# A change to a kernel

A Trainium2 kernel in raw Bass. Each change is traced through the code before it is run; then its result is given, and at the end why.

## The inputs

From the reference program:

~~~python
D_MODEL = 1024
BATCH = 1
SEQ = 512
DEPTH = 2
MLA_HEADS = 8
MLA_NOPE = 64
MLA_ROPE = 32
MLA_V = 64
Q_LORA = 256
KV_LORA = 256
DIFF_HEADS = 4
DIFF_D = 64
D_FF = 4 * D_MODEL
MLA_WIDTH = MLA_HEADS * MLA_V
DIFF_WIDTH = DIFF_HEADS * 2 * DIFF_D
D_MIX = MLA_WIDTH + DIFF_WIDTH
OFF_CQ = 0
OFF_CKV = OFF_CQ + Q_LORA
OFF_KR = OFF_CKV + KV_LORA
OFF_DQ = OFF_KR + MLA_ROPE
OFF_DK = OFF_DQ + DIFF_HEADS * 2 * DIFF_D
OFF_DV = OFF_DK + DIFF_HEADS * 2 * DIFF_D
P_IN = OFF_DV + DIFF_HEADS * 2 * DIFF_D
Q_BLOCK = 128
ROPE_THETA = 10000.0
EPS = 1e-6
SUBLN_EPS = 1e-5
kernel_name = "hybrid_mla_diffattn_alibi_encoder"
_drawn_inputs = setup_inputs
def setup_inputs(seed: int = 0) -> dict:
    key = jax.random.key(seed)
    ks = jax.random.split(key, 18)
    f32 = jnp.float32
    L = DEPTH
    def w(k, shape, fan_in):
        return jax.random.normal(k, shape, f32) * (fan_in ** -0.5)
    def gain(k, shape):
        return 1.0 + 0.01 * jax.random.normal(k, shape, f32)
    return {
        "x": jax.random.normal(ks[0], (BATCH, SEQ, D_MODEL), f32),
        "w_in": w(ks[1], (L, D_MODEL, P_IN), D_MODEL),
        "g_mix": gain(ks[2], (L, D_MODEL)),
        "g_q": gain(ks[3], (L, Q_LORA)),
        "g_kv": gain(ks[4], (L, KV_LORA)),
        "w_uq": w(ks[5], (L, Q_LORA, MLA_HEADS * (MLA_NOPE + MLA_ROPE)), Q_LORA),
        "w_ukv": w(ks[6], (L, KV_LORA, MLA_HEADS * (MLA_NOPE + MLA_V)), KV_LORA),
        "lam_q1": 0.1 * jax.random.normal(ks[7], (L, DIFF_D), f32),
        "lam_k1": 0.1 * jax.random.normal(ks[8], (L, DIFF_D), f32),
        "lam_q2": 0.1 * jax.random.normal(ks[9], (L, DIFF_D), f32),
        "lam_k2": 0.1 * jax.random.normal(ks[10], (L, DIFF_D), f32),
        "g_sub": gain(ks[11], (L, 2 * DIFF_D)),
        "w_out": w(ks[12], (L, D_MIX, D_MODEL), D_MIX),
        "g_mlp": gain(ks[13], (L, D_MODEL)),
        "w_up": w(ks[14], (L, D_MODEL, D_FF), D_MODEL),
        "w_down": w(ks[15], (L, D_FF, D_MODEL), D_FF),
        "g_final": gain(ks[16], (D_MODEL,)),
    }
def setup_inputs(seed=0):
    import zlib
    import numpy as np
    out = dict(_drawn_inputs(seed))
    spreads = {}
    factors = {'g_mix': 5.301,
     'g_q': 8.0,
     'g_kv': 8.0,
     'lam_q2': 4.606,
     'g_sub': 26.975,
     'g_mlp': 5.051,
     'g_final': 32.244}
    for name, (base, spread) in spreads.items():
        noise = np.random.default_rng([zlib.crc32(name.encode()), seed]).standard_normal(out[name].shape)
        drawn = base * np.exp(spread * noise) if base else spread * noise
        out[name] = __import__('jax').numpy.asarray(drawn.astype(out[name].dtype))
    for name, factor in factors.items():
        out[name] = (out[name] * factor).astype(out[name].dtype)
    return out
~~~

## The kernel

This version passes the check below. Parts that the changes do not touch are left out, as marked.

~~~python
import math
from contextlib import ExitStack
import concourse.bass as bass
from concourse import mybir
F32 = mybir.dt.float32
F32R = mybir.dt.float32r
ALU = mybir.AluOpType
ACT = mybir.ActivationFunctionType
AX_X = mybir.AxisListType.X
P = 128
SEQ, D_MODEL, DEPTH = 512, 1024, 2
KD = D_MODEL // P
TT = SEQ // P
MLA_HEADS, NOPE, ROPE, MLA_V = 8, 64, 32, 64
LORA = 256
KC = LORA // P
DIFF_HEADS, DIFF_D = 4, 64
D_FF = 4 * D_MODEL
QK = NOPE + ROPE
DIFF_W = DIFF_HEADS * 2 * DIFF_D
OFF_CQ, OFF_CKV, OFF_KR = 0, LORA, 2 * LORA
OFF_DQ = OFF_KR + ROPE
OFF_DK = OFF_DQ + DIFF_W
OFF_DV = OFF_DK + DIFF_W
P_IN = OFF_DV + DIFF_W
EPS, SUBLN_EPS = 1e-6, 1e-5
ROPE_THETA = 10000.0
FC = 4
CHUNKS = D_FF // (FC * P)
BLK = 1024
NEGD = SEQ + (TT - 1) * P
C_TABQ, C_TABK, C_NEGD = 0, SEQ, 2 * SEQ
C_SIGN = C_NEGD + NEGD
C_INIT = C_SIGN + DEPTH
C_GSC = C_INIT + DEPTH
C_W = C_GSC + DEPTH
G_MIX, G_MLP = 0, DEPTH * KD
G_FINAL = 2 * DEPTH * KD
G_Q = G_FINAL + KD
G_KV = G_Q + DEPTH * KC
G_SUB = G_KV + DEPTH * KC
G_ROWS = G_SUB + DEPTH
SLOPES = [2.0 ** (-8.0 * (h + 1) / DIFF_HEADS) for h in range(DIFF_HEADS)]
DSTEPS = DIFF_HEADS * TT
MSTEPS = MLA_HEADS * TT
STEPS = DSTEPS + MSTEPS
LATENT_USES = ["cq0", "cq1", "ckv0", "ckv1", "kr"]
HEAD_USES = [f"{d}{g}" for g in range(DIFF_HEADS) for d in ("dk", "dq")]
FIRST_USES = HEAD_USES[:4]
def fillers():
    fill = {n: [] for n in range(STEPS)}
    for g in range(2, DIFF_HEADS):
        n = TT * (g - 2)
        for use in (f"dk{g}", f"dq{g}"):
            fill[n].append((use, range(0, KD // 2)))
            fill[n + 1].append((use, range(KD // 2, KD)))
            n += 2
    for n, use in enumerate(("q0", "kp0", "v0", "v1", "v2", "q1", "v3")):
        fill[2 * TT + 1 + n].append((use, range(KC)))
    for hd in range(MLA_HEADS - 2):
        n = DSTEPS + 1 + TT * hd
        if hd % 2 == 0:
            fill[n + 2].append((f"kp{hd // 2 + 1}", range(KC)))
        fill[n].append((f"q{hd + 2}", range(KC)))
    for j, (a, b) in enumerate(OUTD_STEPS):
        fill[a].append((f"outd{j}", range(0, 2)))
        fill[b].append((f"outd{j}", range(2, TT)))
    return fill
OUTD_STEPS = [(23, 24), (26, 28), (31, 32), (34, 36), (39, 40), (41, 42), (43, 44), (45, 46)]
FILL = fillers()
def ended(n):
    if n not in FILL:
        return []
    return [u for u, part in FILL[n] if part[-1] == {"o": TT, "d": KD}.get(u[0], KC) - 1]
FILL_USES = [u for n in range(STEPS) for u in ended(n)]
LAST_Q = f"q{MLA_HEADS - 1}"
HALVES = list(range(KD // 2, KD)) + list(range(KD // 2))
OUTM_USES = [f"outm{j}" for j in HALVES]
def mlp_order():
    order = [("up", 0)]
    for c in range(CHUNKS):
        if c + 1 < CHUNKS:
            order.append(("up", c + 1))
        order.append(("down", c))
    return order
MLP_USES = [f"{kind}{c}_{i}" for kind, c in mlp_order() for i in range(FC if kind == "up" else KD)]
EARLY_USES = LATENT_USES + FIRST_USES + FILL_USES
USES = EARLY_USES + OUTM_USES + MLP_USES
USE = {u: k for k, u in enumerate(USES)}
BANK = {}
# ... lines 91 to 94 left out
NTH = {}
BANK_USES = [0] * 4
# ... lines 97 to 99 left out
MISC = ["mix_c", "mix_b", "q_c", "q_b", "kv_c", "kv_b"]
# ... lines 101 to 103 left out
MISC_AT = {m: k for k, m in enumerate(MISC)}
BLOCKS = [(u, 0) for u in LATENT_USES] + [("dv", b) for b in range(TT)] + [(u, 0) for u in HEAD_USES]
# ... lines 106 to 109 left out
BLOCK_AT = {b: k for k, b in enumerate(BLOCKS)}
NBLK = len(BLOCKS)
STAGES = 2
RING = 4
SLOTS = RING + 1
OUTD_AT, OUTM_AT = BLOCK_AT[("outd", 0)], BLOCK_AT[("outm", 2)]
SLOT = [b % RING if b < OUTD_AT else
# ... lines 117 to 119 left out
STAGE = [b % STAGES for b in range(NBLK)]
assert (NBLK - OUTM_AT) % RING == 0
assert SLOT[BLOCK_AT[("ukv", 0)]] == RING - 1
def previous(b, slots=SLOT):
    before = [a for a in range(b) if slots[a] == slots[b]]
    if before:
        return before[-1]
    return max(a for a in range(NBLK) if slots[a] == slots[b]) - NBLK
CHAIN = 3 + DSTEPS
def trunk(nc, x, w_in, g_mix, g_q, g_kv, w_uq, w_ukv, lam_q1, lam_k1, lam_q2, lam_k2,
          g_sub, w_out, g_mlp, w_up, w_down, g_final, cst, out):
    at_byte = [16512]
    def place(name, shape, dt, at=None):
        size = 4 * int(math.prod(shape[1:]))
        if at is None:
            at = at_byte[0]
            at_byte[0] += -(-size // 32) * 32
        return nc.alloc_sbuf_tensor_at(name, shape, dt, offset=at)
# ... lines 138 to 171 left out
    tmp_s = place("tmp_s", [P, 2, SEQ], F32)
# ... lines 173 to 185 left out
    gsl = place("gsl", [P, DEPTH], F32)
# ... lines 187 to 195 left out
    with ExitStack() as ctx:
        bank = [ctx.enter_context(nc.psum_tensor(f"bank{b}", [P, SEQ], F32)) for b in range(8)]
        MISC_BANK, SC_BANKS, TR_BANKS, DV_BANKS = bank[5], bank[2:5], bank[6:8], [bank[2], bank[3], bank[6], bank[7]]
        Y_BANKS = ([bank[b] for b in (4, 6, 7, 0)], [bank[b] for b in (1, 2, 3, 5)])
        per_layer, counters = {}, []
        def counter(name, per):
            sem = ctx.enter_context(nc.semaphore(name))
            per_layer[id(sem)] = per
            counters.append(sem)
            return sem
        def once(name):
            return ctx.enter_context(nc.semaphore(name))
# ... lines 208 to 211 left out
        misc_done, misc_free = counter("misc_done", len(MISC)), counter("misc_free", len(MISC))
# ... lines 213 to 236 left out
        def val(sem, l, k):
            return (l + 1) * per_layer[id(sem)] + k
        def freed(use):
            return bank_free[BANK[use]]
        def read_out(l, use):
            return freed(use), val(freed(use), l, NTH[use] + 1)
        def taken(l, use):
            return freed(use), val(freed(use), l, NTH[use])
        def stream_ready(l, j):
            return read_out(l - 1, f"down{CHUNKS - 1}_{j}")
# ... lines 247 to 262 left out
        def staged(l, b):
            s = STAGE[b]
            return stage_full[s], (l * STAGE.count(s) + STAGE[:b].count(s) + 1) * 16
        def o_tile(n):
            if n < DIFF_HEADS:
                return dq_hi[:, n, :], dq_lo[:, n, :]
            return u_hi[:, n - DIFF_HEADS, :], u_low(n - DIFF_HEADS)
        def d_keys(g):
            if g == DIFF_HEADS - 1:
                return dk_last[:, 0, :], dk_last[:, 1, :]
            return dk_hi[:, g, :], dk_lo[:, g, :]
        def q_tile(hd):
            return q_pack[0:QK, (hd + 1) % 2, 0, :], q_pack[0:QK, (hd + 1) % 2, 1, :]
        def p_slot(i):
            return (i + 2) % 4
        def e_slot(t):
            return e_t[:, t, :] if t < 4 else e_x[:, t - 4, :]
        def u_low(k):
            return u_lo[:, (k + KD // 2) % KD, :]
        def layers(eng):
            return range(DEPTH)
        def cols(tile, base, l, per=1):
            return tile[:, bass.ds(l * per + base, 1)]
        def block_parts(b):
# ... lines 287 to 354 left out
        def _(pool):
# ... lines 356 to 364 left out
            def power(l, m, k, dst):
                pool.wait_ge(misc_free, val(misc_free, l, m + 1))
                nc.gpsimd.tensor_tensor(dst[:, :], rc[:, :], mhalf[:, :], ALU.pow).then_inc(pow_done, 1)
            for l in layers(pool):
# ... lines 369 to 376 left out
        def _(act):
# ... lines 378 to 381 left out
            def split(l, b):
                s, r = SLOT[b], STAGE[b]
                act.wait_ge(*staged(l, b))
                act.wait_ge(*block_used(l, previous(b)))
                hi, st, parts = block_parts(b)
                for d, f, n in parts:
                    last = nc.scalar.activation(hi(w_hi, s)[:, :, d:d + n], st(r)[:, :, f:f + n], ACT.Copy)
                last.then_inc(w_hi_made, 1)
            def square(l, n, src):
                act.wait_ge(ss_acc, val(ss_acc, l, n - 1))
                nc.scalar.activation(tmp_s[:, n % 2, :], src, ACT.Square).then_inc(sq_ready, 1)
            def exp_diff(l, e, i):
                act.wait_ge(sc_free, val(sc_free, l, e + 1))
                t = e % 6
                nc.scalar.activation(e_slot(t), e_slot(t), ACT.Exp, scale=-1.0, bias=nmx[:, t:t + 1],
                                     accum_out=rsum[:, t:t + 1]).then_inc(e_ready, 1)
            def t1(l, i):
                act.wait_ge(coef_ready, val(coef_ready, l, i + 1))
                t = 2 * (i % 3) + 1
                nc.scalar.activation(e_slot(t), e_slot(t), ACT.Copy, scale=coefs[:, t:t + 1]).then_inc(t1_ready, 1)
            def normalise(l, i):
                act.wait_ge(coef_ready, val(coef_ready, l, DSTEPS + i + 1))
                t = p_slot(i)
                nc.scalar.activation(e_t[:, t, :], e_t[:, t, :], ACT.Copy, scale=coefs[:, t:t + 1]
                                     ).then_inc(p_ready, 1)
            def exp_mla(l, i):
                act.wait_ge(mx_ready, val(mx_ready, l, i + 1))
                act.wait_ge(tr_done, val(tr_done, l, DSTEPS + i - 3))
                if i < 4:
                    act.wait_ge(tr_done, val(tr_done, l, DSTEPS - 2 if i < 2 else DSTEPS))
                e = 2 * DSTEPS + i
                t = p_slot(i)
                nc.scalar.activation(e_t[:, t, :], SC_BANKS[e % 3][:, :], ACT.Exp, bias=nmx[:, t:t + 1],
                                     accum_out=rsum[:, t:t + 1]).then_inc(sc_free, 1)
            def hi_pt(l, n):
                act.wait_ge(tr_done, val(tr_done, l, n + 1))
                if n % TT == 0:
                    g = n // TT
                    act.wait_ge(misc_done, val(misc_done, l, MISC_AT[f"pv{g - 1}"] + 1 if g else 0))
                q = n % TT
                nc.scalar.activation(pt_hi[:, :, q * P:(q + 1) * P], TR_BANKS[n % 2].rearrange("p (k c) -> p k c", k=TT),
                                     ACT.Copy).then_inc(pt_hi_made, 1)
            def gen(l, use):
                if use[0] == "d":
                    i = HEAD_USES.index(use)
                    act.wait_ge(*read_out(l, use))
                    nc.scalar.activation(dq_hi[:, i // 2, :] if i % 2 else d_keys(i // 2)[0], tmp_y[:, i % 2, :], ACT.Copy
                                         ).then_inc(d_hi_made, 1)
                    split(l, BLOCK_AT[(use, 0)] + RING)
                elif use[0] == "v":
                    tt = int(use[1:])
                    act.wait_ge(proj_done, val(proj_done, l, USE[use] + 1))
                    nc.scalar.activation(v_pack[:, tt, :, 0, :], bank[BANK[use]].rearrange("p (h c) -> p h c", h=MLA_HEADS),
                                         ACT.Copy).then_inc(v_hi_made, 1)
                elif use[0] == "k":
                    j = int(use[2:])
                    act.wait_ge(proj_done, val(proj_done, l, USE[use] + 1))
                    act.wait_ge(sc_done, val(sc_done, l, 2 * DSTEPS + TT * (2 * j - 2) if j else 2 * (DSTEPS - TT)))
                    if j == 1:
                        act.wait_ge(misc_done, val(misc_done, l, MISC_AT[f"pv{DIFF_HEADS - 1}"] + 1))
                    for p in range(2):
                        nc.scalar.activation(k_pack[0:NOPE, 2 * (j % 2) + p, 0, :],
                                             bank[BANK[use]][p * NOPE:(p + 1) * NOPE, :], ACT.Copy
                                             ).then_inc(k_hi_made, 1)
                elif use[0] == "q":
                    hd = int(use[1:])
                    act.wait_ge(qf_ready, val(qf_ready, l, hd + 1))
                    act.wait_ge(sc_done, val(sc_done, l, 2 * DSTEPS + TT * (hd - 1) if hd else 2 * (DSTEPS - TT)))
                    nc.scalar.activation(q_tile(hd)[0], tmp_y[0:QK, 0, :], ACT.Copy).then_inc(q_hi_made, 1)
            def pv_out(l, g):
                act.wait_ge(misc_done, val(misc_done, l, MISC_AT[f"pv{g}"] + 1))
                if g < DIFF_HEADS:
                    act.wait_ge(o_lo_made, val(o_lo_made, l, g))
                    nc.scalar.activation(tmp_s[:, 0, :], MISC_BANK[:, :], ACT.Copy)
                    nc.scalar.activation(tmp_s[:, 1, :], MISC_BANK[:, :], ACT.Square).then_inc(misc_free, 1)
                else:
                    act.wait_ge(misc_free, val(misc_free, l, MISC_AT[f"pv{g}"]))
                    nc.scalar.activation(tmp_s[0:MLA_V, 1, :], MISC_BANK[MLA_V:P, :], ACT.Copy).then_inc(o_half, 1)
            def o_split(l, n, t):
                if n < DIFF_HEADS:
                    act.wait_ge(misc_free, val(misc_free, l, MISC_AT[f"sub{n}_b"] + 1))
                else:
                    act.wait_ge(misc_free, val(misc_free, l, MISC_AT[f"pv{2 * n - DIFF_HEADS + 1}"] + 1))
                nc.scalar.activation(t[0], tmp_s[:, 0, :], ACT.Copy).then_inc(o_hi_made, 1)
            for j in range(1, KD, 2):
                act.wait_ge(xt_done, j + 1)
# ... lines 468 to 471 left out
            for l in layers(act):
# ... lines 473 to 505 left out
                                         ).then_inc(dv_hi_made, 1)
                for use in FIRST_USES:
                    gen(l, use)
                for n in range(STEPS + 5):
                    read_pt, last_tile = 3 <= n < STEPS + 3, (n - 3) % TT == TT - 1
                    if read_pt and last_tile:
                        hi_pt(l, n - 3)
                    if 0 < n <= DSTEPS:
                        t1(l, n - 1)
                    elif DSTEPS < n <= STEPS:
                        normalise(l, n - 1 - DSTEPS)
                    if read_pt and not last_tile:
                        hi_pt(l, n - 3)
                    if n < DSTEPS:
                        exp_diff(l, 2 * n, n)
                        exp_diff(l, 2 * n + 1, n)
                    elif n < STEPS:
                        exp_mla(l, n - DSTEPS)
                    if n in (DSTEPS - 4, DSTEPS + 3):
                        for p in (0, 1) if n == DSTEPS - 4 else (2, 3):
                            act.wait_ge(kr_ready, val(kr_ready, l, 1))
                            act.wait_ge(sc_done, val(sc_done, l, 2 * (DSTEPS - TT)))
                            if p >= 2:
                                act.wait_ge(misc_done, val(misc_done, l, MISC_AT[f"pv{DIFF_HEADS - 1}"] + 1))
                            nc.scalar.activation(k_pack[NOPE:QK, p, 0, :], krf[NOPE:QK, :], ACT.Copy
                                                 ).then_inc(krb_hi_made, 1)
                            if p:
                                act.wait_ge(krb_lo_made, val(krb_lo_made, l, 1))
                                nc.scalar.activation(k_pack[NOPE:QK, p, 1, :], k_pack[NOPE:QK, 0, 1, :].bitcast(F32),
                                                     ACT.Copy).then_inc(krb_copied, 1)
                    for use in ended(n - 1):
                        gen(l, use)
                    g, r = divmod(n - 7, TT)
                    if r == 0 and 0 <= g < DIFF_HEADS + MLA_HEADS:
                        pv_out(l, g)
                    if r == 3 and 0 <= g < DIFF_HEADS:
                        o_split(l, g, o_tile(g))
                    if r == 2 and g >= DIFF_HEADS and (g - DIFF_HEADS) % 2 == 1:
                        hd = g - DIFF_HEADS
                        if hd < MLA_HEADS:
                            o_split(l, DIFF_HEADS + hd // 2, o_tile(DIFF_HEADS + hd // 2))
                    if n in OUT_SPLITS:
                        split(l, OUT_SPLITS[n])
                o_split(l, KD - 1, o_tile(KD - 1))
                for k, j in enumerate(HALVES):
                    if k % 2:
                        split(l, OUTM_AT + k // 2 + RING)
                    act.wait_ge(*read_out(l, f"outm{j}"))
                    square(l, KD + 2 * KC + k, h[:, j, :])
                    if k < KD // 2:
                        nc.scalar.activation(u_hi[:, j, :], h[:, j, :], ACT.Copy, scale=cols(g_cols, G_MLP + j, l, KD)
                                             ).then_inc(u_hi_made, 1)
                for j in HALVES[KD // 2:]:
                    act.wait_ge(proj_done, val(proj_done, l, USE[OUTM_USES[-1]] + 1))
                    nc.scalar.activation(u_hi[:, j, :], h[:, j, :], ACT.Copy, scale=cols(g_cols, G_MLP + j, l, KD)
                                         ).then_inc(u_hi_made, 1)
                b = BLOCK_AT[("up0", 0)]
# ... lines 563 to 588 left out
        def _(dve):
            chain = [0]
            def link(l, ins):
                chain[0] += 1
                ins.then_inc(chain_done, 1)
                dve.wait_ge(chain_done, val(chain_done, l, chain[0]))
            def split(l, b):
                s, r = SLOT[b], STAGE[b]
                dve.wait_ge(w_hi_made, val(w_hi_made, l, b + 1))
                if BLOCKS[b][0] == "kr":
                    dve.wait_ge(*block_used(l, previous(b)))
                hi, st, parts = block_parts(b)
                for d, f, n in parts:
                    dst = (hi(w_hi, s)[:, :, 2 * ROPE + d:2 * ROPE + d + n] if BLOCKS[b][0] == "kr"
                           else hi(w_lo, s)[:, :, d:d + n])
                    last = nc.vector.tensor_tensor(dst, st(r)[:, :, f:f + n],
                                                   hi(w_hi, s)[:, :, d:d + n].bitcast(F32), ALU.subtract)
                last.then_inc(w_lo_made, 1)
            def add_square(l, n, first):
                dve.wait_ge(sq_ready, val(sq_ready, l, n + 1))
                if first:
                    nc.vector.tensor_copy(ss[:, :], tmp_s[:, n % 2, :]).then_inc(ss_acc, 1)
                else:
                    dve.wait_ge(ss_acc, val(ss_acc, l, n))
                    nc.vector.tensor_tensor(ss[:, :], ss[:, :], tmp_s[:, n % 2, :], ALU.add).then_inc(ss_acc, 1)
            def stat_col(l, m, count, eps):
                dve.wait_ge(misc_done, val(misc_done, l, m + 1))
                nc.vector.tensor_scalar(rc[:, :], MISC_BANK[:, 0:TT], 1.0 / count, eps, ALU.mult, ALU.add
                                        ).then_inc(misc_free, 1)
            def stat_diag(l, k, src):
                dve.wait_ge(pow_done, val(pow_done, l, k + 1))
                for tt in range(TT):
                    last = nc.vector.tensor_scalar(diag[:, tt, :], ident[:, :], src[:, tt:tt + 1], None, ALU.mult)
                last.then_inc(diag_ready, 1)
            def stat_row(l, m, dst):
                dve.wait_ge(misc_done, val(misc_done, l, m + 1))
                nc.vector.tensor_copy(dst, MISC_BANK[:, :]).then_inc(misc_free, 1)
                dve.wait_ge(misc_free, val(misc_free, l, m + 1))
            def ttr(l, e):
                i, m = divmod(e, 2)
                hd, qt = divmod(i, TT)
                dve.wait_ge(sc_done, val(sc_done, l, e + 1))
                dve.wait_ge(tr_done, val(tr_done, l, i - 2 if i >= 3 else 0))
                off = C_NEGD + (TT - 1 - qt) * P
                nc.vector.tensor_tensor_reduce(e_slot(e % 6), SC_BANKS[e % 3][:, :], consts[:, off:off + SEQ],
                                               -SLOPES[hd], 3.0e38, ALU.add, ALU.min, nmx[:, e % 6:e % 6 + 1]
                                               ).then_inc(sc_free, 1)
            def coef(l, i):
                t = 2 * (i % 3)
                dve.wait_ge(e_ready, val(e_ready, l, 2 * i + 2))
                link(l, nc.vector.reciprocal(coefs[:, t:t + 2], rsum[:, t:t + 2]))
                nc.vector.tensor_scalar(coefs[:, t + 1:t + 2], coefs[:, t + 1:t + 2], cols(lam_b, 0, l), None, ALU.mult
                                        ).then_inc(coef_ready, 1)
            def weights(l, i):
                t = 2 * (i % 3)
                dve.wait_ge(t1_ready, val(t1_ready, l, i + 1))
                nc.vector.scalar_tensor_tensor(out=e_slot(t), in0=e_slot(t), scalar=coefs[:, t:t + 1],
                                               in1=e_slot(t + 1), op0=ALU.mult, op1=ALU.subtract
                                               ).then_inc(w_ready, 1)
            def row_max(l, i):
                e = 2 * DSTEPS + i
                dve.wait_ge(sc_done, val(sc_done, l, e + 1))
                nc.vector.tensor_reduce(nmx[:, p_slot(i):p_slot(i) + 1], SC_BANKS[e % 3][:, :], AX_X, ALU.max, negate=True
                                        ).then_inc(mx_ready, 1)
            def inverse_sum(l, i):
                dve.wait_ge(sc_free, val(sc_free, l, 2 * DSTEPS + i + 1))
                nc.vector.reciprocal(coefs[:, p_slot(i):p_slot(i) + 1], rsum[:, p_slot(i):p_slot(i) + 1]).then_inc(coef_ready, 1)
            def lo_pt(l, n):
                q = n % TT
                dve.wait_ge(pt_hi_made, val(pt_hi_made, l, n + 1))
                piece = lambda t: t[:, :, q * P:(q + 1) * P]
                nc.vector.tensor_tensor(piece(pt_lo), TR_BANKS[n % 2].rearrange("p (k c) -> p k c", k=TT),
                                        piece(pt_hi).bitcast(F32), ALU.subtract).then_inc(pt_lo_made, 1)
            def gen(l, use):
                b = bank[BANK[use]]
                dve.wait_ge(proj_done, val(proj_done, l, USE[use] + 1))
                if use[0] == "d":
                    i = HEAD_USES.index(use)
                    dve.wait_ge(d_lo_made, val(d_lo_made, l, max(0, i - 1)))
                    if i % 2 == 0:
                        nc.vector.tensor_tensor(tmp_y[:, 0, :], b[:, :], rb[:, :], ALU.mult).then_inc(freed(use), 1)
                    else:
                        c = DIFF_D ** -0.5 / SLOPES[i // 2]
                        nc.vector.scalar_tensor_tensor(out=tmp_y[:, 1, :], in0=b[:, :], scalar=c, in1=rb[:, :],
                                                       op0=ALU.mult, op1=ALU.mult).then_inc(freed(use), 1)
                elif use[0] == "o":
                    j = int(use[4:])
                    dve.wait_ge(sq_ready, val(sq_ready, l, j + 1))
                    nc.vector.tensor_tensor(h[:, j, :], h[:, j, :], b[:, :], ALU.add).then_inc(freed(use), 1)
                elif use[0] == "q":
                    dve.wait_ge(d_lo_made, val(d_lo_made, l, 2 * DIFF_HEADS))
                    dve.wait_ge(q_lo_made, val(q_lo_made, l, int(use[1:])))
                    nc.vector.tensor_tensor(tmp_y[0:QK, 0, :], b[0:QK, :], tabq[0:QK, :], ALU.mult)
                    nc.vector.tensor_tensor(tmp_y[NOPE:QK, 1, :], b[QK:P, :], tabq[QK:P, :], ALU.mult
                                            ).then_inc(freed(use), 1)
                    dve.wait_ge(*read_out(l, use))
                    nc.vector.tensor_tensor(tmp_y[NOPE:QK, 0, :], tmp_y[NOPE:QK, 0, :], tmp_y[NOPE:QK, 1, :], ALU.add
                                            ).then_inc(qf_ready, 1)
            def gen_low(l, use):
# ... lines 688 to 707 left out
                elif use[0] == "q":
                    hd = int(use[1:])
                    dve.wait_ge(q_hi_made, val(q_hi_made, l, hd + 1))
                    nc.vector.tensor_tensor(q_tile(hd)[1], tmp_y[0:QK, 0, :], q_tile(hd)[0].bitcast(F32), ALU.subtract).then_inc(q_lo_made, 1)
            def o_low(l, n, t):
                dve.wait_ge(o_hi_made, val(o_hi_made, l, n + 1))
                nc.vector.tensor_tensor(t[1], tmp_s[:, 0, :], t[0].bitcast(F32), ALU.subtract
                                        ).then_inc(o_lo_made, 1)
            def pv_out(l, g):
                hd = g - DIFF_HEADS
                p = (hd % 2) * MLA_V
                dve.wait_ge(o_half, val(o_half, l, hd + 1))
                dve.wait_ge(o_lo_made, val(o_lo_made, l, DIFF_HEADS + hd // 2))
                nc.vector.tensor_tensor(tmp_s[p:p + MLA_V, 0, :], MISC_BANK[0:MLA_V, :], tmp_s[0:MLA_V, 1, :], ALU.add
                                        ).then_inc(misc_free, 1)
            def stream_low(l, k, j):
                dve.wait_ge(u_hi_made, val(u_hi_made, l, KD + k + 1))
                nc.vector.scalar_tensor_tensor(out=u_low(j), in0=h[:, j, :], scalar=cols(g_cols, G_MLP + j, l, KD),
                                               in1=u_hi[:, j, :].bitcast(F32), op0=ALU.mult, op1=ALU.subtract
                                               ).then_inc(u_lo_made, 1)
# ... lines 728 to 738 left out
            for l in layers(dve):
# ... lines 740 to 752 left out
                for k, use in enumerate(LATENT_USES):
                    b = bank[BANK[use]]
                    dve.wait_ge(proj_done, val(proj_done, l, USE[use] + 1))
                    if use != "kr":
                        nc.vector.tensor_tensor(e_t[:, k, :], b[:, :], rb[:, :], ALU.mult).then_inc(freed(use), 1)
                        if use == "cq1":
                            add_square(l, KD, True)
# ... lines 760 to 776 left out
                for b in range(TT):
# ... lines 778 to 783 left out
                    if b == 1:
                        stat_row(l, MISC_AT["q_b"], rb_c[:, :])
                        for t in range(KC):
                            nc.vector.scalar_tensor_tensor(out=e_t[:, t, :], in0=e_t[:, t, :],
                                                           scalar=cols(g_cols, G_Q + t, l, KC), in1=rb_c[:, :],
                                                           op0=ALU.mult, op1=ALU.mult).then_inc(c_ready, 1)
                    if b == 2:
                        stat_col(l, MISC_AT["kv_c"], LORA, EPS)
# ... lines 792 to 797 left out
                for t in range(KC, 2 * KC):
                    nc.vector.scalar_tensor_tensor(out=e_t[:, t, :], in0=e_t[:, t, :],
                                                   scalar=cols(g_cols, G_KV + t - KC, l, KC), in1=rb_c[:, :],
                                                   op0=ALU.mult, op1=ALU.mult).then_inc(c_ready, 1)
                for t in range(KC, 2 * KC):
                    dve.wait_ge(c_hi_made, val(c_hi_made, l, t + 1))
# ... lines 804 to 820 left out
                for n in range(STEPS + 5):
                    read_pt, last_tile = 3 <= n < STEPS + 3, (n - 3) % TT == TT - 1
                    if read_pt and last_tile:
                        lo_pt(l, n - 3)
                    if 0 < n <= DSTEPS:
                        coef(l, n - 1)
                    if n < DSTEPS:
                        ttr(l, 2 * n)
                        ttr(l, 2 * n + 1)
                    elif n == DSTEPS:
                        weights(l, n - 1)
                        row_max(l, 0)
                    elif n <= STEPS:
                        inverse_sum(l, n - 1 - DSTEPS)
                        if n < STEPS:
                            row_max(l, n - DSTEPS)
                    g, r = divmod(n - 8, TT)
                    if r == 0 and 0 <= g < DIFF_HEADS:
                        stat_col(l, MISC_AT[f"sub{g}_c"], 2 * DIFF_D, SUBLN_EPS)
                    if r == 0 and DIFF_HEADS <= g < DIFF_HEADS + MLA_HEADS - 1:
                        pv_out(l, g)
                    if 0 < n < DSTEPS:
                        weights(l, n - 1)
                    if read_pt and not last_tile:
                        lo_pt(l, n - 3)
                    if n == DSTEPS - 4:
                        dve.wait_ge(krb_hi_made, val(krb_hi_made, l, 1))
                        nc.vector.tensor_tensor(k_pack[NOPE:QK, 0, 1, :], krf[NOPE:QK, :],
                                                k_pack[NOPE:QK, 0, 0, :].bitcast(F32), ALU.subtract
                                                ).then_inc(krb_lo_made, 1)
                    for use in ended(n - 1):
                        if use[0] in "vk":
                            gen_low(l, use)
                    for use in ended(n - 2):
                        if use[0] in "dq":
                            gen_low(l, use)
                    for use in ended(n - 1):
                        if use[0] not in "vk":
                            gen(l, use)
                    if r == 0 and 0 <= g < DIFF_HEADS:
                        stat_diag(l, 3 + g, rs)
                    if r == 2 and 0 <= g < DIFF_HEADS:
                        dve.wait_ge(misc_done, val(misc_done, l, MISC_AT[f"sub{g}_b"] + 1))
                        nc.vector.scalar_tensor_tensor(out=tmp_s[:, 0, :], in0=tmp_s[:, 0, :], scalar=cols(gsl, 0, l),
                                                       in1=MISC_BANK[:, :], op0=ALU.mult, op1=ALU.mult
                                                       ).then_inc(misc_free, 1)
                    if r == 3 and 0 <= g < DIFF_HEADS:
                        o_low(l, g, o_tile(g))
                    if r == 1 and g >= DIFF_HEADS and (g - DIFF_HEADS) % 2 == 1 and g < DIFF_HEADS + MLA_HEADS - 1:
                        hd = g - DIFF_HEADS
                        o_low(l, DIFF_HEADS + hd // 2, o_tile(DIFF_HEADS + hd // 2))
                    if n - 1 in OUT_SPLITS:
                        split(l, OUT_SPLITS[n - 1])
                pv_out(l, DIFF_HEADS + MLA_HEADS - 1)
                o_low(l, KD - 1, o_tile(KD - 1))
                for k, j in enumerate(HALVES):
                    use = f"outm{j}"
                    dve.wait_ge(proj_done, val(proj_done, l, USE[use] + 1))
                    nc.vector.tensor_tensor(h[:, j, :], h[:, j, :], bank[BANK[use]][:, :], ALU.add).then_inc(freed(use), 1)
                    if k % 2:
                        split(l, OUTM_AT + k // 2 + RING)
                    add_square(l, KD + 2 * KC + k, k == 0)
                    if k < KD // 2:
                        dve.wait_ge(*read_out(l, use))
                        stream_low(l, k, j)
                for k, j in list(enumerate(HALVES))[KD // 2:]:
# ... lines 887 to 929 left out
        def _(pe):
            def three(acc, terms, first, last):
                for t, ((a_hi, a_lo), (b_hi, b_lo)) in enumerate(terms):
                    for m, (a, b) in enumerate(((a_hi, b_hi), (a_hi, b_lo), (a_lo, b_hi))):
                        mm = nc.tensor.matmul(acc, a, b, start=first and t == 0 and m == 0,
                                              stop=last and t == len(terms) - 1 and m == 2)
                return mm
            def wtile(s, k, w=P):
                return w_hi[:, s, k * w:(k + 1) * w], w_lo[:, s, k * w:(k + 1) * w]
            def u(k):
                return u_hi[:, k, :], u_low(k)
            def stat_c(l, m, src=None):
                pe.wait_ge(misc_free, val(misc_free, l, m))
                for tt in range(TT):
                    mm = nc.tensor.matmul(MISC_BANK[:, tt:tt + 1], (ss[:, tt * P:(tt + 1) * P] if src is None
                                                                   else src[:, tt * P:(tt + 1) * P]),
                                          ones[:, 0:1], start=True, stop=True)
                mm.then_inc(misc_done, 1)
            def stat_b(l, m, k):
                pe.wait_ge(diag_ready, val(diag_ready, l, k + 1))
                pe.wait_ge(misc_free, val(misc_free, l, m))
                nc.tensor.matmul(MISC_BANK[:, :], ones[:, :], diag.rearrange("p t c -> p (t c)"), start=True, stop=True
                                 ).then_inc(misc_done, 1)
            def scores_diff(l, n, m):
                hd, qt = divmod(n, TT)
                if qt == 0:
                    pe.wait_ge(d_lo_made, val(d_lo_made, l, 2 * hd + 2))
                e = 2 * n + m
                pe.wait_ge(sc_free, val(sc_free, l, e - 2))
                rows = slice(m * DIFF_D, (m + 1) * DIFF_D)
                three(SC_BANKS[e % 3][:, :],
                      [((dq_hi[rows, hd, qt * P:(qt + 1) * P], dq_lo[rows, hd, qt * P:(qt + 1) * P]),
                        tuple(k[rows, :] for k in d_keys(hd)))], True, True).then_inc(sc_done, 1)
            def scores(l, n):
                hd, qt = divmod(n - DSTEPS, TT)
                e = DSTEPS + n
                if qt == 0:
                    pe.wait_ge(q_lo_made, val(q_lo_made, l, hd + 1))
                    pe.wait_ge(krb_lo_made, val(krb_lo_made, l, 1))
                    pe.wait_ge(krb_copied, val(krb_copied, l, 1 if hd < 2 else 3))
                    pe.wait_ge(*read_out(l, f"kp{hd // 2}"))
                pe.wait_ge(sc_free, val(sc_free, l, e - 2))
                three(SC_BANKS[e % 3][:, :],
                      [(tuple(q[:, qt * P:(qt + 1) * P] for q in q_tile(hd)),
                        (k_pack[0:QK, hd % 4, 0, :], k_pack[0:QK, hd % 4, 1, :]))], True, True).then_inc(sc_done, 1)
            def turn(l, n):
                t = 2 * (n % 3) if n < DSTEPS else p_slot(n - DSTEPS)
                if n < DSTEPS:
                    pe.wait_ge(w_ready, val(w_ready, l, n + 1))
                else:
                    pe.wait_ge(p_ready, val(p_ready, l, n - DSTEPS + 1))
                pe.wait_ge(pt_lo_made, val(pt_lo_made, l, n - 1))
                for kt in range(TT):
                    mm = nc.tensor.transpose(TR_BANKS[n % 2][:, kt * P:(kt + 1) * P], e_slot(t)[:, kt * P:(kt + 1) * P],
                                             ident[:, :])
                mm.then_inc(tr_done, 1)
            def values(l, g):
                m = MISC_AT[f"pv{g}"]
                pe.wait_ge(pt_lo_made, val(pt_lo_made, l, TT * (g + 1)))
                pe.wait_ge(misc_free, val(misc_free, l, m))
                if g < DIFF_HEADS:
                    c = slice(g * 2 * DIFF_D, (g + 1) * 2 * DIFF_D)
                    three(MISC_BANK[:, :], [((dv_hi[:, kt, c], dv_lo[:, kt, c]), (pt_hi[:, kt, :], pt_lo[:, kt, :]))
                                            for kt in range(TT)], True, True).then_inc(misc_done, 1)
                    return
                hd = g - DIFF_HEADS
                if hd == 0:
                    for tt in range(TT):
                        pe.wait_ge(*read_out(l, f"v{tt}"))
                for kt in range(TT):
                    for pt in (pt_hi, pt_lo):
                        mm = nc.tensor.matmul(MISC_BANK[:, :], v_pack[:, kt, hd, :, :].rearrange("p a c -> p (a c)"),
                                              pt[:, kt, :], start=(kt == 0 and pt is pt_hi), stop=(kt == TT - 1 and pt is pt_lo))
                mm.then_inc(misc_done, 1)
            def block_ready(l, b):
                return (w_hi_made, val(w_hi_made, l, b + 1)), (w_lo_made, val(w_lo_made, l, b + 1))
            def head_sum(l, use, part):
                high, low = block_ready(l, BLOCK_AT[(use, 0)])
                pe.wait_ge(*high)
                pe.wait_ge(*low)
                pe.wait_ge(*taken(l, use))
                for t in part:
                    mm = three(bank[BANK[use]][:, :], [(wtile(SLOT[BLOCK_AT[(use, 0)]], t), u(t))], t == 0, t == KD - 1)
                if part[-1] == KD - 1:
                    mm.then_inc(proj_done, 1)
            def out_sum(l, use, part):
                j, name = int(use[4:]), use[:4]
                high, low = block_ready(l, BLOCK_AT[(name, j // 2)])
                pe.wait_ge(*high)
                pe.wait_ge(*low)
                pe.wait_ge(*taken(l, use))
                s = SLOT[BLOCK_AT[(name, j // 2)]]
                for t in part:
                    n = t if name == "outd" else DIFF_HEADS + t
                    pe.wait_ge(o_lo_made, val(o_lo_made, l, n + 1))
                    w = tuple(x[:, s, t * 256 + (j % 2) * P:t * 256 + (j % 2 + 1) * P] for x in (w_hi, w_lo))
                    mm = three(bank[BANK[use]][:, :], [(w, o_tile(n))], t == 0, t == TT - 1)
                if part[-1] == TT - 1:
                    mm.then_inc(proj_done, 1)
            def latent_sum(l, use):
                pe.wait_ge(*taken(l, use))
                acc = bank[BANK[use]][:, :]
                i = int(use.lstrip("vqkp"))
                terms = []
                for k in range(KC):
                    block_at = BLOCK_AT[("uq" if use[0] == "q" else "ukv", k)]
                    s = SLOT[block_at]
                    high, low = block_ready(l, block_at)
                    pe.wait_ge(*high)
                    pe.wait_ge(*low)
                    if use[0] == "q":
                        terms.append((wtile(s, i), (c_hi[:, k, :], c_lo[:, k, :])))
                        continue
                    wv = [t[:, s, :] for t in (w_hi, w_lo)]
                    if use[0] == "k":
                        terms.append((tuple(w[:, i * P:(i + 1) * P] for w in wv), (c_hi[:, KC + k, :], c_lo[:, KC + k, :])))
                    else:
                        terms.append((tuple(c[:, KC + k, i * P:(i + 1) * P] for c in (c_hi, c_lo)),
                                      tuple(w[:, MLA_HEADS * NOPE:] for w in wv)))
                three(acc, terms, True, True).then_inc(proj_done, 1)
# ... lines 1050 to 1059 left out
            for l in layers(pe):
# ... lines 1061 to 1086 left out
                for b in range(TT):
# ... lines 1088 to 1100 left out
                    if b == 1:
                        stat_b(l, MISC_AT["q_b"], 1)
                    if b == 2:
                        pe.wait_ge(ss_acc, val(ss_acc, l, KD + 4))
                        stat_c(l, MISC_AT["kv_c"])
                    if b == 3:
                        stat_b(l, MISC_AT["kv_b"], 2)
                for use in FIRST_USES:
                    head_sum(l, use, range(KD))
                pe.wait_ge(dv_lo_made, val(dv_lo_made, l, TT))
                if l == 0:
                    pe.wait_ge(lam_m, 1)
                    nc.tensor.matmul(bank[7][:, 0:DEPTH], ones[0:4, :], lam_s[:, 2:2 + DEPTH], start=True, stop=True
                                     ).then_inc(lam_m, 1)
                for m in range(4):
                    scores_diff(l, m // 2, m % 2)
                for n in range(STEPS + 1):
                    if n + 2 < DSTEPS:
                        scores_diff(l, n + 2, 0)
                    elif n + 2 < STEPS:
                        scores(l, n + 2)
                    for use, part in FILL.get(n, []):
                        if use[0] == "d":
                            head_sum(l, use, part)
                        elif use[0] == "o":
                            out_sum(l, use, part)
                        else:
                            if use == "q0":
                                pe.wait_ge(c_lo_made, val(c_lo_made, l, 2 * KC))
                            latent_sum(l, use)
                    if n >= STEPS - 1:
                        out_sum(l, OUTM_USES[n - STEPS + 1], range(0, 2))
                    g, r = divmod(n - TT - 2, TT)
                    if r == 0 and g >= 0:
                        values(l, g)
                    if n + 2 < DSTEPS:
                        scores_diff(l, n + 2, 1)
                    if r == 1 and 0 <= g < DIFF_HEADS:
                        stat_c(l, MISC_AT[f"sub{g}_c"], tmp_s[:, 1, :])
                    if n:
                        turn(l, n - 1)
                    if r == 2 and 0 <= g < DIFF_HEADS:
                        stat_b(l, MISC_AT[f"sub{g}_b"], 3 + g)
                pe.wait_ge(sc_free, val(sc_free, l, 2 * DSTEPS + MSTEPS))
                for use in OUTM_USES[2:4]:
                    out_sum(l, use, range(0, 2))
                values(l, DIFF_HEADS + MLA_HEADS - 1)
                for use in OUTM_USES[:4]:
                    out_sum(l, use, range(2, TT - 1))
                for use in OUTM_USES[:4]:
                    out_sum(l, use, range(TT - 1, TT))
                for use in OUTM_USES[4:]:
                    out_sum(l, use, range(TT))
                def up_sum(l, c, i, part):
                    use = f"up{c}_{i}"
                    high, low = block_ready(l, BLOCK_AT[(f"up{c}", i)])
                    pe.wait_ge(*high)
                    pe.wait_ge(*low)
                    pe.wait_ge(*taken(l, use))
                    for k in part:
                        if c == 0:
# ... lines 1162 to 1168 left out
                for i in range(FC - 1):
                    up_sum(l, 0, i, range(KD // 2, KD))
                    if i == 0:
                        pe.wait_ge(ss_acc, val(ss_acc, l, 2 * KD + 2 * KC))
                        stat_c(l, MISC_AT["mlp_c"])
                    if i == 1:
# ... lines 1175 to 1202 left out
            stat_c(DEPTH, 0)
            pe.wait_ge(misc_free, val(misc_free, DEPTH, 1))
            pe.wait_ge(gh_made, KD)
            for tt in range(TT):
# ... lines 1207 to 1210 left out
OUT_SPLITS = dict(zip((19, 29, 37, 39, 41, 43, 45, 48), range(OUTD_AT, OUTM_AT + TT)))
_INS = ["x", "w_in", "g_mix", "g_q", "g_kv", "w_uq", "w_ukv", "lam_q1", "lam_k1", "lam_q2", "lam_k2",
# ... lines 1213 to 1233 left out
def kernel(**inputs):
# ... lines 1235 to 1239 left out
    for name in _INS:
        a = np.ascontiguousarray(inputs[name])
        arrays[f"in_{name}"] = a
        args.append(nc.dram_tensor(f"in_{name}", a.shape, mybir.dt.from_np(a.dtype), kind="ExternalInput").ap())
    c = shape_constants(np)
    arrays["in_cst"] = c
    args.append(nc.dram_tensor("in_cst", c.shape, F32, kind="ExternalInput").ap())
    args.append(nc.dram_tensor("out_0", (1, SEQ, D_MODEL), F32, kind="ExternalOutput").ap())
# ... lines 1248 to 1251 left out
~~~

## The check

Each version is built for the chip and then run in the instruction-level simulator with its race detector on. The run must end, and the outputs must be finite and agree with the reference within bounds. A version can fail by a data race, a semaphore race, a deadlock, NaN or inf, wrong values, a read of memory that it has not written, or a refusal by the build. The simulator fills memory that was never written with NaN and refuses most reads of bytes that still belong to an earlier tile.

## Change 1, to the kernel above

~~~diff
--- before.py
+++ after.py
@@ -60,13 +60,13 @@
     for hd in range(MLA_HEADS - 2):
         n = DSTEPS + 1 + TT * hd
         if hd % 2 == 0:
-            fill[n + 2].append((f"kp{hd // 2 + 1}", range(KC)))
+            fill[n + (1 if hd else 2)].append((f"kp{hd // 2 + 1}", range(KC)))
         fill[n].append((f"q{hd + 2}", range(KC)))
     for j, (a, b) in enumerate(OUTD_STEPS):
         fill[a].append((f"outd{j}", range(0, 2)))
         fill[b].append((f"outd{j}", range(2, TT)))
     return fill
-OUTD_STEPS = [(23, 24), (26, 28), (31, 32), (34, 36), (39, 40), (41, 42), (43, 44), (45, 46)]
+OUTD_STEPS = [(23, 24), (27, 28), (31, 32), (35, 36), (39, 40), (41, 42), (43, 44), (45, 46)]
 FILL = fillers()
 def ended(n):
     if n not in FILL:
@@ -521,6 +521,9 @@
                         exp_diff(l, 2 * n + 1, n)
                     elif n < STEPS:
                         exp_mla(l, n - DSTEPS)
+                    g, r = divmod(n - 7, TT)
+                    if r == 0 and 0 <= g < DIFF_HEADS + MLA_HEADS:
+                        pv_out(l, g)
                     if n in (DSTEPS - 4, DSTEPS + 3):
                         for p in (0, 1) if n == DSTEPS - 4 else (2, 3):
                             act.wait_ge(kr_ready, val(kr_ready, l, 1))
@@ -535,9 +538,6 @@
                                                      ACT.Copy).then_inc(krb_copied, 1)
                     for use in ended(n - 1):
                         gen(l, use)
-                    g, r = divmod(n - 7, TT)
-                    if r == 0 and 0 <= g < DIFF_HEADS + MLA_HEADS:
-                        pv_out(l, g)
                     if r == 3 and 0 <= g < DIFF_HEADS:
                         o_split(l, g, o_tile(g))
                     if r == 2 and g >= DIFF_HEADS and (g - DIFF_HEADS) % 2 == 1:
@@ -843,6 +843,11 @@
                         weights(l, n - 1)
                     if read_pt and not last_tile:
                         lo_pt(l, n - 3)
+                    if r == 2 and 0 <= g < DIFF_HEADS:
+                        dve.wait_ge(misc_done, val(misc_done, l, MISC_AT[f"sub{g}_b"] + 1))
+                        nc.vector.scalar_tensor_tensor(out=tmp_s[:, 0, :], in0=tmp_s[:, 0, :], scalar=cols(gsl, 0, l),
+                                                       in1=MISC_BANK[:, :], op0=ALU.mult, op1=ALU.mult
+                                                       ).then_inc(misc_free, 1)
                     if n == DSTEPS - 4:
                         dve.wait_ge(krb_hi_made, val(krb_hi_made, l, 1))
                         nc.vector.tensor_tensor(k_pack[NOPE:QK, 0, 1, :], krf[NOPE:QK, :],
@@ -859,11 +864,6 @@
                             gen(l, use)
                     if r == 0 and 0 <= g < DIFF_HEADS:
                         stat_diag(l, 3 + g, rs)
-                    if r == 2 and 0 <= g < DIFF_HEADS:
-                        dve.wait_ge(misc_done, val(misc_done, l, MISC_AT[f"sub{g}_b"] + 1))
-                        nc.vector.scalar_tensor_tensor(out=tmp_s[:, 0, :], in0=tmp_s[:, 0, :], scalar=cols(gsl, 0, l),
-                                                       in1=MISC_BANK[:, :], op0=ALU.mult, op1=ALU.mult
-                                                       ).then_inc(misc_free, 1)
                     if r == 3 and 0 <= g < DIFF_HEADS:
                         o_low(l, g, o_tile(g))
                     if r == 1 and g >= DIFF_HEADS and (g - DIFF_HEADS) % 2 == 1 and g < DIFF_HEADS + MLA_HEADS - 1:
@@ -1119,6 +1119,9 @@
                         scores_diff(l, n + 2, 0)
                     elif n + 2 < STEPS:
                         scores(l, n + 2)
+                    g, r = divmod(n - TT - 2, TT)
+                    if r == 3 and 0 <= g < DIFF_HEADS:
+                        stat_b(l, MISC_AT[f"sub{g}_b"], 3 + g)
                     for use, part in FILL.get(n, []):
                         if use[0] == "d":
                             head_sum(l, use, part)
@@ -1130,17 +1133,14 @@
                             latent_sum(l, use)
                     if n >= STEPS - 1:
                         out_sum(l, OUTM_USES[n - STEPS + 1], range(0, 2))
-                    g, r = divmod(n - TT - 2, TT)
                     if r == 0 and g >= 0:
                         values(l, g)
                     if n + 2 < DSTEPS:
                         scores_diff(l, n + 2, 1)
+                    if n:
+                        turn(l, n - 1)
                     if r == 1 and 0 <= g < DIFF_HEADS:
                         stat_c(l, MISC_AT[f"sub{g}_c"], tmp_s[:, 1, :])
-                    if n:
-                        turn(l, n - 1)
-                    if r == 2 and 0 <= g < DIFF_HEADS:
-                        stat_b(l, MISC_AT[f"sub{g}_b"], 3 + g)
                 pe.wait_ge(sc_free, val(sc_free, l, 2 * DSTEPS + MSTEPS))
                 for use in OUTM_USES[2:4]:
                     out_sum(l, use, range(0, 2))
~~~

### Trace

1. Hunks in order.
- `fillers`: kp2 and kp3 move one fill step earlier. kp1 stays.
- `OUTD_STEPS`: the first halves of outd1 and outd3 move from 26 to 27 and from 34 to 35.
- ACT: `pv_out(l, g)` moves ahead of the krb copies and of `for use in ended(n - 1): gen(l, use)`. It touches tmp_s, MISC_BANK, misc_done, o_lo_made and misc_free.
- DVE: the `sub{g}_b` multiply moves ahead of the krb subtraction, `gen_low` and `gen`. It touches tmp_s, MISC_BANK and misc_free.
- PE: `stat_b` goes from r == 2 at the end of a step to r == 3 after the first scores. `stat_c` now follows `turn`.

2. Fill table, with DSTEPS = 16 and TT = 4. The list ("q0","kp0","v0","v1","v2","q1","v3") falls on steps 9 to 15, so q0 ends at 9, kp0 at 10 and q1 at 14. Then come q2 at 17, kp1 at 19, q3 at 21, outd0 at 23/24, q4 at 25, kp2 at 26, outd1 at 27/28, q5 at 29. kp2 formerly ended at 27, still between q4 and outd1. Does `USES` order change? It does not, and 33, 34, 35/36 behave alike for q6, kp3, outd3. `FILL_USES` is built from the same table, so proj_done counts match issue order.

3. Does kp2 overwrite k_pack slots 0 and 1 too early? Its ACT `gen` waits for sc_done at 32 + 4·2 = 40, which covers heads 0 and 1. Their last scores are n = 23, issued at PE step 21. The wait closes it.

4. Does the PE misc order stay the same? For g: values at step 6+4g, stat_c at 7+4g, stat_b now at 9+4g, next values at 10+4g. For g = 3 these are 18, 19, 21, 22. The sequence pv, sub_c, sub_b is kept, and each waits on misc_free.

5. Can delayed stat_b block its reader? DVE reads it at n = 10+4g. For g = 0, PE step 9 first issues `scores_diff(l, 11, 0)`, e = 22, which needs sc_free 20. That comes from the ttr calls of DVE step 9. diag_ready comes from `stat_diag` at DVE step 8. Both precede DVE step 10, so the moved multiply at step 10 can be reached. It finishes before ACT's `o_split(l, 0, …)` at n = 10, which waits `misc_free … sub0_b + 1`.

6. Can stat_c after `turn` block? At g = 0, PE step 7 runs turn(6), needing w_ready 7 from DVE step 7. stat_col waits at DVE step 8, after that. At g = 3, turn(18) needs p_ready from ACT normalise(2) at n = 19, ahead of that step's pv_out. No cycle here.

7. Now the ACT move. Trips run at n = 7, 11, 15, 19 for g = 0 to 3. `pv_out` also contains `act.wait_ge(o_lo_made, val(o_lo_made, l, g))`. For g = 0 the count asks for nothing from this layer. For g = 1, at n = 11, it needs the first increment, made by `o_low(l, 0, …)`. That runs on DVE where `r == 3` with `divmod(n - 8, TT)`, so n = 11, near the end of the step.

8. What does DVE do earlier in its step 11? `for use in ended(n - 1): if use[0] in "vk": gen_low(l, use)`. ended(10) is kp0 by step 2, so `gen_low(l, "kp0")` precedes o_low. Its k branch is left out. The printed facts: `gen` on DVE has no k branch, `scores` waits for `read_out` of kp, and ACT `gen` for k writes `k_pack[…, 0, :]` and increments k_hi_made. The low part is the remainder after that high part, as in the printed q branch, which waits q_hi_made, so it depends on ACT's `gen(l, "kp0")`.

9. Where is that on ACT? In step n = 11, `for use in ended(n - 1): gen(l, use)`, now after pv_out(1). Before the change gen came first. Now ACT holds at o_lo_made until DVE's o_low(0); DVE holds in gen_low(kp0) until ACT's gen(kp0), queued behind the held ACT wait. Could another instruction raise either? o_low is the only printed o_lo_made increment, and its first call is at n = 11; k_hi_made's only printed increment is in that ACT branch. Each engine's stream runs in order, so the cycle has no exit.

10. Other trips: g = 2 at n = 15 has ended(14) = q1, whose `gen_low` comes a step later on DVE. DVE's own `gen` for q1 waits on earlier results only, so no cycle. g = 3 at n = 19 has ended(18) empty. For MLA heads, pv_out waits on misc_free from earlier steps. Only kp0 collides.

11. Weighing: the fill and PE moves keep their order. The ACT move makes a circular wait in layer 0 at n = 11, on every schedule, before any output is made. The one unseen piece is gen_low's k branch, and its need for the high half is fixed by what it must subtract. The forecast is a hang.

Verdict before the run: it deadlocks (chance of passing: 4 in 100).

### Result

The version deadlocked.

~~~text
DeadlockException: Deadlock detected!
simulate(): machine quiescent with 31 timeline(s) still parked — deadlock:
  core 0 I-1046: parked on SemWait { wait: SyncWait { sync_type: semaphore, id: 148, ant_name: Some("o_lo_made"), wait_mode: sem_ge_imm, wait_value: Some(9), wait_reg: None }, receive_overhead_ns: 8 }
  core 0 I-229: parked on SemWait { wait: SyncWait { sync_type: semaphore, id: 102, ant_name: Some("w_hi_made"), wait_mode: sem_ge_imm, wait_value: Some(115), wait_reg: None }, receive_overhead_ns: 0 }
  core 0 I-3164: parked on SemWait { wait: SyncWait { sync_type: semaphore, id: 131, ant_name: Some("k_hi_made"), wait_mode: sem_ge_imm, wait_value: Some(9), wait_reg: None }, receive_overhead_ns: 7 }
[cut]
~~~

## Trying a fix

Step 9 found this fault. o_lo_made 9 is ACT's wait in pv_out(l, 1), 8 + 1; k_hi_made 9 is, likely, DVE's in gen_low for kp0. w_hi_made 115 waits on the stalled ACT stream. Putting o_low before gen_low supplies the count and keeps pv_out early.

~~~diff
--- before.py
+++ after.py
@@ -849,4 +849,6 @@
                                                        in1=MISC_BANK[:, :], op0=ALU.mult, op1=ALU.mult
                                                        ).then_inc(misc_free, 1)
+                    if r == 3 and 0 <= g < DIFF_HEADS:
+                        o_low(l, g, o_tile(g))
                     if n == DSTEPS - 4:
                         dve.wait_ge(krb_hi_made, val(krb_hi_made, l, 1))
@@ -865,6 +867,4 @@
                     if r == 0 and 0 <= g < DIFF_HEADS:
                         stat_diag(l, 3 + g, rs)
-                    if r == 3 and 0 <= g < DIFF_HEADS:
-                        o_low(l, g, o_tile(g))
                     if r == 1 and g >= DIFF_HEADS and (g - DIFF_HEADS) % 2 == 1 and g < DIFF_HEADS + MLA_HEADS - 1:
                         hd = g - DIFF_HEADS
~~~

At n = 11 DVE's o_low(0) needs only o_hi_made from ACT's o_split at n = 10, so ACT passes pv_out(1) and reaches gen for kp0. The same holds at 15, 19 and 23. Counts and total increments stay the same, and tmp_s is still read before pv_out overwrites it. The remaining risk is a race that the deadlock hid, in a left-out branch, in the earlier kp2 or kp3, or in the delayed stat_b. It looks small. Chance of passing: 88 in 100.

The patched version passed the check.

The run confirms that putting `o_low` before `gen_low` cures the fault in the simulator; the patched version was not run on a chip. Every move of the change stays; at n = 11, 15, 19 and 23 DVE's generation work now follows `o_low`. Moving only ACT's kp0 `gen` ahead of `pv_out` is another place, untested. The k branch of `gen_low` was guessed. "The same holds at 15, 19 and 23" is false for 23: `pv_out(l, 4)` waits on `misc_free`, not `o_lo_made`.

## Why change 1 failed

The deciding rule is from the code: each engine's stream waits in program order, so an increment queued behind a held wait cannot release it. Before the change `gen` stood ahead of `pv_out` on ACT, so kp0's high half did not depend on the same layer's `o_low(0)`. The Trainium skill's PSUM page calls the ScalarE and VectorE queues strict FIFO, so a chip would hang too (not run).

The trace in hindsight. Steps 7 to 9 decided it, and they hold. Step 8 inferred the left-out k branch of `gen_low` from the q branch; the wait on `k_hi_made` in the message bears it out, and so does the pass once only `o_low` had moved. The patched version keeps the fill, `stat_b` and `stat_c` moves that steps 2 to 6 cleared, so together they hold in the simulator.

To carry over. When a wait is moved earlier in one engine's stream, list what now stands behind it, and check whether any other engine needs some of that, directly or through further waits, before the increment the wait is for is reached.
